# A change to a kernel

A Trainium2 kernel in raw Bass. Each change is traced through the code before it is run; then its result is given, and at the end why.

## The inputs

From the reference program:

~~~python
D_MODEL = 1024
BATCH = 1
SEQ = 1024
DEPTH = 2
DEC_BATCH = 8
DEC_SEQ = 4
PAST_LEN = 4096
PAGE_SIZE = 128
HEAD_DIM = 64
N_HEADS_A = 8
N_HEADS_B = 8
N_KV_B = 2
GQA_GROUP = N_HEADS_B // N_KV_B
DILATED_GROUPS = ((128, 1), (512, 4), (2048, 16))
WIN_A = max(w for w, _ in DILATED_GROUPS)
WIN_B = 128
BLOCK = 128
ROT_DIM = HEAD_DIM // 4
ROPE_THETA = 500000.0
EPS = 1e-6
SCALE = HEAD_DIM ** -0.5
W_A = N_HEADS_A * HEAD_DIM
W_B = N_HEADS_B * HEAD_DIM
W_KVB = N_KV_B * HEAD_DIM
MIX_WIDTH = W_A + W_B
IN_COLS = 3 * W_A + W_B + 2 * W_KVB
SPLITS = (W_A, 2 * W_A, 3 * W_A, 3 * W_A + W_B, 3 * W_A + W_B + W_KVB)
D_FF = -(-8 * D_MODEL // (3 * 256)) * 256
kernel_name = "hymba_dilated_swa_sink_decoder_step"
_drawn_inputs = setup_inputs
def setup_inputs(seed: int = 0) -> dict:
    key = jax.random.key(seed)
    ks = jax.random.split(key, 18)
    f32 = jnp.float32
    la = min(WIN_A, PAST_LEN)
    lb = min(WIN_B, PAST_LEN)
    nrm = lambda k, shape, scale=1.0: scale * jax.random.normal(k, shape, f32)
    gain = lambda k, shape: 1.0 + 0.02 * jax.random.normal(k, shape, f32)
    return {
        "x_prompt": nrm(ks[0], (BATCH, SEQ, D_MODEL)),
        "x_sample": nrm(ks[1], (DEC_BATCH, DEC_SEQ, D_MODEL)),
        "cache_a": nrm(ks[2], (DEPTH, DEC_BATCH, la, 2, N_HEADS_A, HEAD_DIM)),
        "cache_b": nrm(ks[3], (DEPTH, DEC_BATCH, lb, 2, N_KV_B, HEAD_DIM)),
        "attn_norm": gain(ks[4], (DEPTH, D_MODEL)),
        "w_in": nrm(ks[5], (DEPTH, D_MODEL, IN_COLS), D_MODEL ** -0.5),
        "q_norm_a": gain(ks[6], (DEPTH, HEAD_DIM)),
        "k_norm_a": gain(ks[7], (DEPTH, HEAD_DIM)),
        "q_norm_b": gain(ks[8], (DEPTH, HEAD_DIM)),
        "k_norm_b": gain(ks[9], (DEPTH, HEAD_DIM)),
        "sinks_b": nrm(ks[10], (DEPTH, N_HEADS_B)),
        "out_norm_a": gain(ks[11], (DEPTH, W_A)),
        "out_norm_b": gain(ks[12], (DEPTH, W_B)),
        "w_out": nrm(ks[13], (DEPTH, MIX_WIDTH, D_MODEL), MIX_WIDTH ** -0.5),
        "ffn_norm": gain(ks[14], (DEPTH, D_MODEL)),
        "w_gate_up": nrm(ks[15], (DEPTH, D_MODEL, 2 * D_FF), D_MODEL ** -0.5),
        "w_down": nrm(ks[16], (DEPTH, D_FF, D_MODEL), D_FF ** -0.5),
    }
def setup_inputs(seed=0):
    import zlib
    import numpy as np
    out = dict(_drawn_inputs(seed))
    spreads = {}
    factors = {'q_norm_a': 3.937,
     'k_norm_a': 3.351,
     'q_norm_b': 4.147,
     'k_norm_b': 3.182,
     'sinks_b': 2.727,
     'out_norm_a': 3.779,
     'out_norm_b': 3.805,
     'ffn_norm': 3.801}
    for name, (base, spread) in spreads.items():
        noise = np.random.default_rng([zlib.crc32(name.encode()), seed]).standard_normal(out[name].shape)
        drawn = base * np.exp(spread * noise) if base else spread * noise
        out[name] = __import__('jax').numpy.asarray(drawn.astype(out[name].dtype))
    for name, factor in factors.items():
        out[name] = (out[name] * factor).astype(out[name].dtype)
    return out
~~~

## The kernel

This version passes the check below. Parts that the changes do not touch are left out, as marked.

~~~python
from contextlib import ExitStack
import math
import numpy as np
import concourse.bass as bass
from concourse import mybir
F32 = mybir.dt.float32
F32R = mybir.dt.float32r
ACT = mybir.ActivationFunctionType
ALU = mybir.AluOpType
AX = mybir.AxisListType
ds = bass.ds
P = 128
D = 1024
DC = D // P
SEQ = 1024
QT = SEQ // P
DEPTH = 2
NB, TS = 8, 4
NS = NB * TS
T = SEQ + NS
NW = 3
W = T // NW
HD = 64
HA, HB, KVB = 8, 8, 2
NP = HA // 2
LA, LB = 2048, 128
PAST = 4096
FF = 2816
FI = FF // (2 * P)
# ... lines 30 to 40 left out
GQA, GKA, GQB, GKB, GATT, GFFN, GOUT = 0, 1, 2, 3, 4, 12, 20
NG = 28
# ... lines 43 to 79 left out
def trunk(nc, x_prompt, x_sample, cache_a, cache_b, attn_norm, w_in, q_norm_a, k_norm_a, q_norm_b,
# ... lines 81 to 85 left out
    with ExitStack() as ctx:
# ... lines 87 to 89 left out
        def sem(name):
            return ctx.enter_context(nc.semaphore(name))
        class Signal:
            def __init__(self, name, per_layer, starts=0):
                self.sem, self.per_layer, self.starts = sem(name), per_layer, starts
            def at(self, layer, count):
                return layer * self.per_layer + count + self.starts
        ident = tensor(ctx, "ident", [P, P])
# ... lines 98 to 103 left out
        gains_all = tensor(ctx, "gains_all", [P, DEPTH * NG])
# ... lines 105 to 108 left out
        xm = tensor(ctx, "xm", [P, DC, T])
# ... lines 110 to 133 left out
        xy_tile = [kt_all[:, i, 0:SEQ] for i in range(1 + NP)] + [v_all[:, i].rearrange("p j n -> p (j n)") for i in range(NP)]
# ... lines 135 to 175 left out
        sq0 = tensor(hidden, "sq0", [P, 4, W])
        acc0 = tensor(hidden, "acc0", [P, T])
        hidden.close()
        dense.close()
        ps = ctx.enter_context(nc.psum_tensor("ps", [P, 8, 512], F32))
        ident_in = sem("ident_in")
        consts_in = sem("consts_in")
        eps_set = sem("eps_set")
        x_tile_in = [sem(f"x_tile_in{i}") for i in range(QT + 1)]
# ... lines 185 to 191 stand in the diff
        N_GAINS = 8 + 6 * DEPTH
        gains_in = sem("gains_in")
        gains_now = Signal("gains_now", 2)
# ... lines 195 to 201 stand in the diff
        sq_added = Signal("sq_added", 4 + DC - 1)
        sq_summed = Signal("sq_summed", 4)
# ... lines 204 to 297 left out
        f_raw_in = [Signal(f"f_raw_in{j}", 16 * FI) for j in range(3)]
        f_hi_ready = Signal("f_hi_ready", 3 * FI)
        f_split = Signal("f_split", 3 * FI, starts=1)
        HID = 2 * NW
        DOWN = NW * DC
        hid = Signal("hid", HID * FI, starts=1)
        silued = Signal("silued", HID * FI)
        gated = Signal("gated", HID * FI, starts=1)
        act_hi = Signal("act_hi", HID * FI)
# ... lines 307 to 316 stand in the diff
        def banks(b):
            return ps[:, b:b + NW, 0:W]
        def rows_of(t):
            return P if t < QT else NS
# ... lines 321 to 332 left out
        def _(sp):
            for signal in (w_split, rope, o_split, f_split, hid, gated, downed, ffn_added, act_lo, *o_done, *o_added):
                sp.sem_inc(signal.sem, 1)
            def x_load(t):
                src = x_prompt[0, t * P:(t + 1) * P, :] if t < QT else x_sample.rearrange("b t d -> (b t) d")
                sp.dma_start(xy_tile[t][0:rows_of(t), :], src).then_inc(x_tile_in[t], 16)
            sp.dma_start(ident[:], c_ident).then_inc(ident_in, 16)
            sp.dma_start(ones[:], c_ones).then_inc(ident_in, 16)
            for t in range(QT + 1):
# ... lines 342 to 345 left out
                                 ).then_inc(arrived.sem, 16)
# ... lines 347 to 361 stand in the diff
                                 ).then_inc(gains_in, 16)
# ... lines 363 to 370 stand in the diff
                def w_load(u, col):
                    sp.wait_ge(w_split.sem, w_split.at(l, u))
# ... lines 373 to 378 stand in the diff
                    sp.sem_inc(waits_alone, 1)
                    sp.dma_start(layer(new_a_p)[:, 0, :, 0].rearrange(
                        "l (j q) h d -> q (l j) (h d)", q=P)[:, :, p * P:(p + 1) * P],
                        stage[:, 0:SEQ].rearrange("p (j n) -> p j n", j=QT)).then_inc(k_out.sem, 16)
                def v_store(p):
                    sp.wait_ge(v_kept.sem, v_kept.at(l, 6 + 3 * p))
                    sp.sem_inc(waits_alone, 1)
                    sp.dma_start(layer(new_a_p)[:, 0, :, 1].rearrange(
# ... lines 387 to 403 left out
                def k_load(b):
                    arrived, rows = k_in[b % 2].sem, layer(cache_a)[:, b:b + 1, :, 0]
# ... lines 406 to 425 left out
                for dst, src in ((mask_s, c_mask_s), (mask_t, c_mask_t), (pick, c_pick), (fold, c_fold)):
                    sp.dma_start(dst[:], src).then_inc(masks_in.sem, 16)
                sp.dma_start(layer(new_b_p)[:, 0, :, 1].rearrange("l t h d -> (l t) (h d)"),
                             v_all[:, 0, QT - 1, :]).then_inc(v_out.sem, 16)
# ... lines 430 to 436 left out
                for kv in range(2):
                    sp.dma_start(layer(new_a_s)[:, :, LA - TS:LA, kv].rearrange("l b t h d -> (l b) t (h d)"),
                                 kv_rows[:, kv, 0:NP, :].rearrange("q c n -> q (c n)")).then_inc(rows_out.sem, 16)
                    sp.dma_start(layer(new_b_s)[:, :, LB - TS:LB, kv].rearrange("l b t h d -> (l b) t (h d)"),
# ... lines 441 to 450 left out
                sp.wait_ge(rows_out.sem, rows_out.at(l, 64))
# ... lines 452 to 458 stand in the diff
                    sp.dma_start(raw[:, 0:NP, :], wo[:, 0:WA].rearrange(
                        "l (c p) n -> p (l c) n", p=P)).then_inc(o_raw_in[i].sem, 16)
                    for hh in range(2):
                        sp.dma_start(raw[hh * HD:(hh + 1) * HD, NP:DC, :],
                                     wo[:, WA + NP * hh * HD:WA + NP * (hh + 1) * HD].rearrange(
                                         "l (c p) n -> p (l c) n", p=HD)).then_inc(o_raw_in[i].sem, 16)
                o_load(0, 0)
                o_load(1, 1)
                for i in range(2):
                    sp.wait_ge(hf_ready.sem, hf_ready.at(l, 12 + 4 * i))
                    sp.sem_inc(waits_alone, 1)
                    sp.dma_start(xm[:, i * NP:(i + 1) * NP, :].rearrange("p c t -> p (c t)"),
                                 x_spill[:, i * NP * T:(i + 1) * NP * T]).then_inc(x_back[i].sem, 16)
                with sp.Fori(1, DC // 2) as dd:
# ... lines 473 to 478 left out
                with sp.Fori(0, FI) as f:
                    for j in range(3):
                        before = 3 * f + j if j == 0 else 3 * f + j - 1
                        sp.wait_ge(f_split.sem, f_split.at(l, before))
                        sp.sem_inc(waits_alone, 1)
                        if j < 2:
                            sp.dma_start(f_raw[j % 2][:].rearrange("p (c n) -> p c n", c=DC),
                                         layer(w_gate_up)[:, :, ds(j * FF + f * 2 * P, 2 * P)].rearrange(
                                             "l (c p) n -> p (l c) n", p=P)).then_inc(f_raw_in[j].sem, 16)
                        else:
                            sp.dma_start(f_raw[0][:].rearrange("p (a n) -> p a n", a=2),
                                         layer(w_down)[:, ds(f * 2 * P, 2 * P), :].rearrange(
                                             "l (a p) n -> p (l a) n", p=P)).then_inc(f_raw_in[j].sem, 16)
                if l + 1 < DEPTH:
# ... lines 493 to 501 stand in the diff
        @block.gpsimd
        def _(pool):
            nc.gpsimd.memset(eps[:], EPS).then_inc(eps_set, 1)
            def split(l, k, raw_in, raw_count, hi_ready_, split_, raw, hi, lo):
# ... lines 506 to 509 left out
                pool.sem_inc(waits_alone, 1)
# ... lines 511 to 527 stand in the diff
                    nc.gpsimd.memset(z, 0.0).then_inc(zeroed.sem, 1)
                    pool.wait_ge(zeroed.sem, zeroed.at(l, n + 1))
# ... lines 530 to 537 left out
                for p in range(NP - 1):
# ... lines 539 to 542 left out
                    for m in range(2):
                        values = xm[:, p + NP * m, 0:SEQ]
                        nc.gpsimd.tensor_tensor(sq_pairs[m][:, p], values, values, ALU.mult
                                                ).then_inc(pair_squared.sem, 1)
                    if p >= 1:
                        for m in range(2):
                            pool.wait_ge(pair_squared.sem, pair_squared.at(l, done + m + 1))
# ... lines 550 to 556 stand in the diff
                split_o(0, 0)
                split_o(1, 0)
                with pool.Fori(1, DC // 2) as dd:
# ... lines 560 to 563 left out
                def split_f(f, j):
                    pool.wait_ge(f_hi_ready.sem, f_hi_ready.at(l, 3 * f + j + 1))
                    pool.sem_inc(waits_alone, 1)
                    nc.gpsimd.tensor_tensor(f_lo[j][:], f_raw[j % 2][:], f_hi[j][:].bitcast(F32), ALU.subtract
                                            ).then_inc(f_split.sem, 1)
                with pool.Fori(0, NB) as b:
# ... lines 570 to 576 left out
                                   ).then_inc(cache_out.sem, 16)
                    split_f(b, 2)
# ... lines 579 to 585 stand in the diff
                        k = n * (DC - 1) + d - 1
                        if d >= 2:
                            pool.wait_ge(x_added.sem, x_added.at(l, k))
                            pool.sem_inc(waits_alone, 1)
                        piece = acc0[:, n * W:(n + 1) * W]
# ... lines 591 to 599 stand in the diff
                    act.wait_ge(x_tile_turned, 2 * t + g + 1)
                    w = rows_of(t)
                    nc.scalar.activation(xm[:, 4 * g:4 * g + 4, t * P:t * P + w],
                                         ps[:, (2 * t + g) % 8, :].rearrange("p (c n) -> p c n", c=4)[:, :, 0:w],
                                         ACT.Copy).then_inc(x_tile_kept, 1)
            def norm_square(l, c, i, sq):
# ... lines 606 to 608 left out
                chunk = xm[:, c, :] if isinstance(c, int) else xm[:, ds(c, 1), :].rearrange("p c t -> p (c t)")
                nc.scalar.activation(to[:, 0:T], chunk, ACT.Square).then_inc(sq_ready.sem, 1)
# ... lines 611 to 618 left out
            def norm_hi(l, k, hf, hi):
                first, n, before, width = NORMS[k]
# ... lines 621 to 628 stand in the diff
                norm_log(l, 0, banks(5))
                norm_roots(l, 0, banks(5))
                norm_hi(l, 0, hf1, h_hi)
                def head_squares(unit, bank, r):
                    act.wait_ge(projected.sem, projected.at(l, unit + 1))
                    act.wait_ge(rope.sem, rope.at(l, r))
                    nc.scalar.activation(pieces(t_buf[1][:, 0:T]), banks(bank), ACT.Square).then_inc(head_sq.sem, 1)
                def roots_of_heads(n, bank):
                    act.wait_ge(head_summed.sem, head_summed.at(l, n + 1))
                    nc.scalar.activation(pieces(t_buf[1][:, 0:T]), banks(bank), ACT.Ln, scale=1.0 / HD,
                                         bias=eps[:, 0:1]).then_inc(head_root.sem, 1)
                    act.wait_ge(head_root.sem, head_root.at(l, 2 * n + 1))
                    nc.scalar.activation(t_buf[1][:, 0:T], t_buf[1][:, 0:T], ACT.Exp, scale=-0.5
                                         ).then_inc(head_root.sem, 1)
                def stage_v(unit, n):
# ... lines 644 to 646 left out
                    nc.scalar.activation(pieces(stage[:]), banks(0 if n else 3), ACT.Copy).then_inc(v_staged.sem, 1)
                def keep_k(n, bank, rows):
# ... lines 649 to 656 left out
                    nc.scalar.activation(rows, ps[0:NS, bank, 384:512], ACT.Copy).then_inc(k_kept.sem, 1)
                act.wait_ge(projected.sem, projected.at(l, 1))
                act.wait_ge(lo_ready.sem, lo_ready.at(l, 8))
                nc.scalar.activation(pieces(t_buf[1][:, 0:T]), banks(0), ACT.Square).then_inc(head_sq.sem, 1)
# ... lines 661 to 664 left out
                act.dma_start(new_b_p[ds(l, 1), 0, :, 0].rearrange("l t h d -> (l t) (h d)"),
                              stage[:, (QT - 1) * P:QT * P]).then_inc(k_out.sem, 16)
# ... lines 667 to 682 left out
                def keep_probs(d):
                    for g in groups_of[d, 0]:
# ... lines 685 to 688 left out
                        nc.scalar.activation(pt[:, g % 4, 0:(b - a) * P], ps[:, 0 + g % 2, 0:(b - a) * P],
                                             ACT.Copy).then_inc(pt_ready[0].sem, 1)
# ... lines 691 to 714 left out
                def sample():
# ... lines 716 to 720 left out
                    for b in range(NB):
# ... lines 722 to 745 left out
                        nc.scalar.activation(pt_s[:, 0:4, :].rearrange("p c (r k) -> p c r k", r=NP),
                                             ps[:, sample_bank(n), :].rearrange("p (c r k) -> p c r k", c=4, r=NP
                                                                                )[:, :, :, 0:2 * TS],
                                             ACT.Copy).then_inc(s_read[n % 2].sem, 1)
# ... lines 750 to 755 left out
                        nc.scalar.activation(rows_s[:], ps[:, sample_bank(n), :], ACT.Copy).then_inc(s_read[n % 2].sem, 1)
# ... lines 757 to 767 left out
                for d in range(-2, ND + 1):
# ... lines 769 to 775 left out
                        softmax(d + 1, 1)
                    for _ in range(FILL[2 * (d + 2) + 1]):
# ... lines 778 to 784 stand in the diff
                    nc.scalar.activation(sq_few[:, m], xm[:, m * NP:(m + 1) * NP, SEQ:T], ACT.Square
                                         ).then_inc(sq_ready.sem, 1)
# ... lines 787 to 792 left out
                def round_weights(j, f):
                    act.wait_ge(f_raw_in[j].sem, f_raw_in[j].at(l, 16 * (f + 1)))
                    if j < 2:
                        act.wait_ge(hid.sem, hid.at(l, HID * f))
                    else:
                        act.wait_ge(downed.sem, downed.at(l, DOWN * f))
                    nc.scalar.activation(f_hi[j][:], f_raw[j % 2][:], ACT.Copy).then_inc(f_hi_ready.sem, 1)
# ... lines 800 to 814 left out
                def hidden_piece(f, k):
                    a, n = divmod(k, NW)
                    act.wait_ge(hid.sem, hid.at(l, HID * f + k + 1))
                    act.wait_ge(act_lo.sem, act_lo.at(l, HID * f + max(k - 1, 0)))
                    nc.scalar.activation(silu[:, k % 2, :], ps[:, 2 * (k % 2), 0:W], ACT.Silu
                                         ).then_inc(silued.sem, 1)
                    act.wait_ge(gated.sem, gated.at(l, HID * f + k + 1))
                    act.wait_ge(downed.sem, downed.at(l, DOWN * f))
                    nc.scalar.activation(a_hi[:, a, n * W:(n + 1) * W], silu[:, k % 2, :], ACT.Copy
                                         ).then_inc(act_hi.sem, 1)
                with act.Fori(0, FI - 1) as f:
                    hidden_piece(f, 0)
                    hidden_piece(f, 1)
                    round_weights(2, f)
                    for k in range(2, HID):
                        hidden_piece(f, k)
                    round_weights(0, f + 1)
                    round_weights(1, f + 1)
                for k in range(HID):
# ... lines 834 to 849 stand in the diff
            def add_tile(t):
# ... lines 851 to 857 stand in the diff
            def add_squares(l, c, sq, acc):
                dve.wait_ge(sq_ready.sem, sq_ready.at(l, 4 + c + 1))
# ... lines 860 to 862 left out
                nc.vector.tensor_tensor(acc[:, 0:T], acc[:, 0:T], sq[:, 0:T], ALU.add).then_inc(sq_added.sem, 1)
            def norm_chunks(l, k, gain, hf, bank, hi, lo):
                first, n, before, width = NORMS[k]
                dve.wait_ge(rs_spread.sem, rs_spread.at(l, k + 1))
                for c in range(n + 1):
                    if c < n:
                        if before + c >= 2:
                            dve.wait_ge(lo_ready.sem, lo_ready.at(l, before + c - 1))
                        nc.vector.scalar_tensor_tensor(pieces(hf[c % 2][:]), pieces(xm[:, first + c, :]),
                                                       gains[:, gain + first + c:gain + first + c + 1], banks(bank),
                                                       ALU.mult, ALU.mult).then_inc(hf_ready.sem, 1)
                    if c >= 1:
                        dve.wait_ge(hi_ready.sem, hi_ready.at(l, before + c))
# ... lines 876 to 883 stand in the diff
                nc.vector.tensor_copy(gains[:], gains_all[:, ds(l * NG, NG)]).then_inc(gains_now.sem, 1)
# ... lines 885 to 887 left out
                def roped(unit, bank, gain, sign, r, root):
# ... lines 889 to 900 left out
                    nc.vector.tensor_tensor(t_buf[0][:], t_buf[0][:], t_buf[2][:], ALU.add).then_inc(rope.sem, 1)
                    dve.wait_ge(head_root.sem, head_root.at(l, 2 * root + 2))
                    dve.wait_ge(rope.sem, rope.at(l, r + 5))
                def k_rope(unit, bank, gain, r, root, kt):
                    roped(unit, bank, gain, 1.0, r, root)
                    nc.vector.tensor_tensor(kt, t_buf[0][:], t_buf[1][:, 0:T], ALU.mult).then_inc(rope.sem, 1)
                def q_rope(unit, bank, gain, r, root, q, rows):
                    roped(unit, bank, gain, -1.0, r, root)
                    nc.vector.tensor_tensor(q, t_buf[0][:, 0:SEQ], t_buf[1][:, 0:SEQ], ALU.mult).then_inc(rope.sem, 1)
                    for hh in range(2):
                        half = slice(hh * HD, (hh + 1) * HD)
# ... lines 912 to 938 left out
                def mask_and_min(d, c):
# ... lines 940 to 943 left out
                    for hh in range(2):
# ... lines 945 to 958 left out
                        nc.vector.tensor_tensor_reduce(probs_of(d, hh)[:, a:a + w], ps[:, 3 + k % 3, 0:w], mask, SCALE,
                                                       before, ALU.add, ALU.min, final).then_inc(masked.sem, 1)
# ... lines 961 to 980 left out
                def min_near(b):
# ... lines 982 to 984 left out
                    nc.vector.tensor_tensor_reduce(p_s[:, 0:WIN], ps[:, bank, :], mask_s[:, 0:WIN], SCALE, 3e38,
                                                   ALU.add, ALU.min, st_s[:, 0:1]).then_inc(s_read[n % 2].sem, 1)
# ... lines 987 to 1016 left out
                def add_sinks(p):
                    dve.wait_ge(sink_exped.sem, sink_exped.at(l, 2 * p + 2))
                    window = sum_p[:, 32 * p:32 * p + 32].rearrange("p (i m h) -> p m h i", m=2, h=2)[:, 1]
                    nc.vector.tensor_tensor(window, window, sink_p[:], ALU.add).then_inc(sums_ready.sem, 1)
# ... lines 1021 to 1030 left out
                def sample():
# ... lines 1032 to 1034 left out
                    nc.vector.reduce_sum(st_s[0:NS, 10:11], p_s[0:NS, 0:HB], AX.X).then_inc(sink_s.sem, 1)
# ... lines 1036 to 1047 left out
                    for b in range(NB):
# ... lines 1049 to 1101 left out
                        for hh in range(2):
                            half = slice(hh * HD, (hh + 1) * HD)
# ... lines 1104 to 1128 left out
                        keep_probs(d)
                next(beside, None)
# ... lines 1131 to 1137 stand in the diff
                    nc.vector.tensor_tensor(hf2[m][:, 0:SEQ], sq_pairs[m][:, 0], sq2[m][:, 0:SEQ], ALU.add
                                            ).then_inc(sq_added.sem, 1)
                    dve.wait_ge(sq_ready.sem, sq_ready.at(l, 2 * m + 2))
                    nc.vector.reduce_sum(hf2[m][:, SEQ:T], sq_few[:, m].rearrange("p c n -> p n c"), AX.X
                                         ).then_inc(sq_added.sem, 1)
                dve.wait_ge(sq_summed.sem, sq_summed.at(l, 3))
                norm_chunks(l, 1, GOUT, hf2, 5, g_hi, g_lo)
                norm_chunks(l, 2, GOUT, hf2, 5, g_hi, g_lo)
                def add_mixed(dd, i):
                    dve.wait_ge(o_done[i].sem, o_done[i].at(l, dd + 1))
                    chunk = pieces(xm[:, ds(2 * dd + i, 1), :].rearrange("p c t -> p (c t)"))
                    nc.vector.tensor_tensor(chunk, chunk, banks(3 * i), ALU.add).then_inc(o_added[i].sem, 1)
# ... lines 1150 to 1156 left out
                dve.sem_inc(waits_alone, 1)
                with dve.Fori(1, DC // 2) as dd:
# ... lines 1159 to 1165 stand in the diff
                        nc.vector.tensor_tensor(silu[:, k % 2, :], silu[:, k % 2, :], ps[:, 2 * (k % 2) + 1, 0:W],
                                                ALU.mult).then_inc(gated.sem, 1)
                        dve.wait_ge(act_hi.sem, act_hi.at(l, HID * f + k + 1))
                        nc.vector.tensor_tensor(a_lo[:, a, n * W:(n + 1) * W], silu[:, k % 2, :],
                                                a_hi[:, a, n * W:(n + 1) * W].bitcast(F32), ALU.subtract
                                                ).then_inc(act_lo.sem, 1)
                    for n in range(NW):
                        for d in range(DC):
                            dve.wait_ge(downed.sem, downed.at(l, DOWN * f + n * DC + d + 1))
# ... lines 1175 to 1187 stand in the diff
            for t in range(QT + 1):
                pe.wait_ge(x_tile_in[t], 16)
                w = rows_of(t)
                for g in range(2):
                    if 2 * t + g >= 8:
                        pe.wait_ge(x_tile_kept, 2 * t + g - 7)
                    for c in range(4):
                        mm = pe.transpose(ps[:, (2 * t + g) % 8, c * P:c * P + w],
                                          xy_tile[t][0:w, (4 * g + c) * P:(4 * g + c + 1) * P], ident[0:w, 0:w])
                    mm.then_inc(x_tile_turned, 1)
# ... lines 1198 to 1211 stand in the diff
                def project(u, slot, bank, ns):
                    pe.wait_ge(w_split.sem, w_split.at(l, u + 1))
                    for n in ns:
                        mm = product(pe, ps[:, bank + n, 0:W], lambda a, c: (w_hi, w_lo)[a][:, slot, c, :],
                                     lambda a, c: (h_hi, h_lo)[a][:, c, n * W:(n + 1) * W], DC)
                    if NW - 1 in ns:
                        mm.then_inc(projected.sem, 1)
                def sum_heads(bank, n, r):
                    pe.wait_ge(head_sq.sem, head_sq.at(l, n + 1))
                    pe.wait_ge(rope.sem, rope.at(l, r + 1))
                    for c in range(NW):
                        mm = pe.matmul(ps[:, bank + c, 0:W], blocks[:], t_buf[1][:, c * W:(c + 1) * W],
                                       start=True, stop=True)
                    mm.then_inc(head_summed.sem, 1)
                def turn(src, rest, done):
                    for g in range(2):
                        for c in range(4):
                            mm = pe.transpose(ps[:, 6 + g, c * P:(c + 1) * P],
                                              src[:, (4 * g + c) * P:(4 * g + c + 1) * P], ident[:])
                        mm.then_inc(done.sem, 1)
                    pe.transpose(ps[0:NS, rest, 384:512], src[:, SEQ:T], ident[:]).then_inc(done.sem, 1)
# ... lines 1233 to 1283 left out
                def score(d, c):
# ... lines 1285 to 1288 left out
                    for hh in range(2):
                        half = slice(hh * HD, (hh + 1) * HD)
# ... lines 1291 to 1307 left out
                def mix(d):
# ... lines 1309 to 1314 left out
                    for c in range(len(tiles)):
                        for hh in range(2):
                            half = slice(hh * HD, (hh + 1) * HD)
# ... lines 1318 to 1365 left out
                def sample():
# ... lines 1367 to 1375 left out
                    pe.transpose(ps[:, bank, 0:P], k_last[0][:], ident[:]).then_inc(s_filled.sem, 1)
# ... lines 1377 to 1483 left out
                        turn_probs(d, 1)
# ... lines 1485 to 1491 stand in the diff
                pe.wait_ge(rs_logged.sem, rs_logged.at(l, 3))
                for c in range(DC):
                    pe.wait_ge(lo_ready.sem, lo_ready.at(l, 8 + c + 1))
                    for i, n in ((0, 0), (0, 1), (0, 2), (1, 0), (1, 1)):
                        mm = product(pe, ps[:, 3 * i + n, 0:W], lambda a, _: (f_hi, f_lo)[a][2][:, i * D + c * P:i * D + (c + 1) * P],
                                     lambda a, _: (g_hi, g_lo)[a][:, c, n * W:(n + 1) * W], 1,
# ... lines 1498 to 1500 left out
                product(pe, ps[:, 5, 0:W], lambda a, c: (f_hi, f_lo)[a][2][:, D + c * P:D + (c + 1) * P],
                        lambda a, c: (g_hi, g_lo)[a][:, c, 2 * W:3 * W], DC).then_inc(o_done[1].sem, 1)
# ... lines 1503 to 1513 left out
                def hidden_chunk(k, c):
                    a, n = divmod(k, NW)
                    for j in range(2):
                        mm = product(pe, ps[:, 2 * (k % 2) + j, 0:W],
                                     lambda h, _: (f_hi, f_lo)[h][j][:, c * 2 * P + a * P:c * 2 * P + (a + 1) * P],
                                     lambda h, _: (g_hi, g_lo)[h][:, c, n * W:(n + 1) * W], 1,
                                     start=(c == 0), stop=(c == DC - 1))
                    return mm
                def hidden_piece(f, k):
                    pe.wait_ge(gated.sem, gated.at(l, HID * f + max(k - 1, 0)))
# ... lines 1524 to 1530 stand in the diff
                        for d in range(DC):
                            x = n * DC + d
                            pe.wait_ge(ffn_added.sem, ffn_added.at(l, DOWN * f + max(x - 3, 0)))
                            product(pe, ps[:, 4 + x % 4, 0:W],
# ... lines 1535 to 1540 stand in the diff
                    for k in range(2):
                        mm = hidden_chunk(k, c)
                        if c == DC - 1:
                            mm.then_inc(hid.sem, 1)
# ... lines 1545 to 1565 stand in the diff
         (DEPTH, NB, LA, 2, HA, HD), (DEPTH, NB, LB, 2, KVB, HD)]
# ... lines 1567 to 1580 left out
~~~

## The check

Each version is built for the chip and then run in the instruction-level simulator with its race detector on. The run must end, and the outputs must be finite and agree with the reference within bounds. A version can fail by a data race, a semaphore race, a deadlock, NaN or inf, wrong values, a read of memory that it has not written, or a refusal by the build. The simulator fills memory that was never written with NaN and refuses most reads of bytes that still belong to an earlier tile.

## Change 1, to the kernel above

~~~diff
--- before.py
+++ after.py
@@ -185,7 +185,8 @@
         x_tile_turned = sem("x_tile_turned")
         x_tile_kept = sem("x_tile_kept")
         y_tile_turned = sem("y_tile_turned")
-        y_tile_kept = sem("y_tile_kept")
+        y_kept_act = sem("y_kept_act")
+        y_kept_dve = sem("y_kept_dve")
         y_tile_out = sem("y_tile_out")
         met = sem("met")
         waits_alone = sem("waits_alone")
@@ -195,7 +196,9 @@
         spilled = Signal("spilled", 16)
         zeroed = Signal("zeroed", 2)
         x_tile_squared = sem("x_tile_squared")
-        x_added = Signal("x_added", (DC - 1) * NW, starts=QT + 1)
+        x_tile_added = sem("x_tile_added")
+        x_added = Signal("x_added", (DC - 1) * (NW - 1))
+        x_last_added = Signal("x_last_added", DC - 1)
         x_squared = Signal("x_squared", DC * NW)
         pair_squared = Signal("pair_squared", 2 * (2 * NP - 3))
         sq_ready = Signal("sq_ready", 4 + DC)
@@ -307,10 +310,9 @@
         act_lo = Signal("act_lo", HID * FI, starts=1)
         downed = Signal("downed", DOWN * FI, starts=1)
         ffn_added = Signal("ffn_added", DOWN * FI, starts=1)
-        MEETS = 2
-        def meet(eng, layer, k):
+        def meet(eng, layer):
             eng.drain().then_inc(met, 1)
-            eng.wait_ge(met, 5 + layer * 5 * MEETS + 5 * (k + 1))
+            eng.wait_ge(met, 5 * (layer + 1))
             eng.sem_inc(waits_alone, 1)
         def pieces(ap):
             return ap.rearrange("p (n w) -> p n w", n=NW)
@@ -347,15 +349,6 @@
             w_first(0)
             for dst, src in ((blocks, c_blocks), (cos, c_cos), (sin, c_sin), (mask_a, c_mask_a), (mask_b, c_mask_b)):
                 sp.dma_start(dst[:], src).then_inc(consts_in, 16)
-            for hh in range(2):
-                half = slice(hh * HD, (hh + 1) * HD)
-                by_layer = gains_all[half, :].rearrange("p (l g) -> p l g", l=DEPTH)
-                for g, src in ((GQA, q_norm_a), (GKA, k_norm_a), (GQB, q_norm_b), (GKB, k_norm_b)):
-                    sp.dma_start(by_layer[:, :, g], src.rearrange("l p -> p l")).then_inc(gains_in, 16)
-                for l in range(DEPTH):
-                    sp.dma_start(by_layer[:, l, GOUT + NP:GOUT + 2 * NP],
-                                 out_norm_b[l, hh * NP * HD:(hh + 1) * NP * HD].rearrange(
-                                     "(c p) -> p c", p=HD)).then_inc(gains_in, 16)
             for l in range(DEPTH):
                 for g, src, n in ((GATT, attn_norm, DC), (GFFN, ffn_norm, DC), (GOUT, out_norm_a, NP)):
                     sp.dma_start(gains_all[:, l * NG + g:l * NG + g + n], src[l].rearrange("(c p) -> p c", p=P)
@@ -363,8 +356,6 @@
                 sp.dma_start(sinks_all[:, l * HB:(l + 1) * HB], sinks_b[l:l + 1].broadcast_to((P, HB))
                              ).then_inc(gains_in, 16)
             sp.wait_ge(x_tile_kept, 2 * (QT + 1))
-            sp.drain().then_inc(met, 1)
-            sp.wait_ge(met, 5)
             for l in range(DEPTH):
                 def layer(ap):
                     return ap[ds(l, 1)]
@@ -373,6 +364,9 @@
                     sp.sem_inc(waits_alone, 1)
                     sp.dma_start(w_raw[:], layer(w_in)[:, :, ds(col, P)].rearrange(
                         "l (c p) n -> p (l c) n", p=P)).then_inc(w_raw_in.sem, 16)
+                if l >= 1:
+                    sp.wait_ge(ffn_added.sem, ffn_added.at(l - 1, DOWN * FI))
+                    sp.sem_inc(waits_alone, 1)
                 sp.dma_start(x_spill, xm[:].rearrange("p c t -> p (c t)")).then_inc(spilled.sem, 16)
                 def k_store(p):
                     sp.wait_ge(k_kept.sem, k_kept.at(l, 6 + 3 * p))
@@ -452,7 +446,7 @@
                 sp.sem_inc(waits_alone, 1)
                 sp.wait_ge(v_out.sem, v_out.at(l, 16 * (1 + NP)))
                 sp.sem_inc(waits_alone, 1)
-                meet(sp, l, 0)
+                meet(sp, l)
                 def o_load(i, u):
                     raw = f_raw[i][:, 0:D].rearrange("p (c n) -> p c n", c=DC)
                     wo = layer(w_out)[:, :, ds(u * P, P)]
@@ -493,9 +487,10 @@
                     sp.wait_ge(f_split.sem, f_split.at(l, 3 * FI))
                     sp.sem_inc(waits_alone, 1)
                     w_first(l + 1)
-                meet(sp, l, 1)
             for t in range(QT + 1):
-                sp.wait_ge(y_tile_kept, 2 * (t + 1))
+                sp.wait_ge(y_kept_act, 2 * (t + 1) if t < 5 else t + 6)
+                if t >= 5:
+                    sp.wait_ge(y_kept_dve, t - 4)
                 dst = y_prompt[0, t * P:(t + 1) * P, :] if t < QT else y_sample.rearrange("b t d -> (b t) d")
                 sp.dma_start(dst, xy_tile[t][0:rows_of(t), :]).then_inc(y_tile_out, 16)
             sp.wait_ge(y_tile_out, 16 * (QT + 1))
@@ -511,17 +506,18 @@
                 nc.gpsimd.tensor_tensor(lo, raw, hi.bitcast(F32), ALU.subtract).then_inc(split_.sem, 1)
             for t in range(QT + 1):
                 if t >= 2:
-                    pool.wait_ge(x_added.sem, t - 1)
+                    pool.wait_ge(x_tile_added, t - 1)
                 pool.wait_ge(x_tile_kept, 2 * (t + 1))
                 pool.sem_inc(waits_alone, 1)
                 tile = xm[:, :, t * P:t * P + rows_of(t)]
                 nc.gpsimd.tensor_tensor(sq_tile[t % 2][:, :, 0:rows_of(t)], tile, tile, ALU.mult
                                         ).then_inc(x_tile_squared, 1)
-            pool.drain().then_inc(met, 1)
-            pool.wait_ge(met, 5)
             for l in range(DEPTH):
                 def split_w(k, raw_count, slot):
                     split(l, k, w_raw_in, raw_count, w_hi_ready, w_split, w_raw[:], w_hi[:, slot], w_lo[:, slot])
+                if l >= 1:
+                    pool.wait_ge(hid.sem, hid.at(l - 1, HID * FI))
+                    pool.sem_inc(waits_alone, 1)
                 split_w(0, 16, 0)
                 split(l, 1, w_second_in, 16, w_hi_ready, w_split, w_second, w_hi[:, 1], w_lo[:, 1])
                 for n, z in enumerate((q_rows_a[:], q_rows_b[:])):
@@ -550,7 +546,7 @@
                             pool.sem_inc(waits_alone, 1)
                             nc.gpsimd.tensor_tensor(sq_pairs[m][:, 0], sq_pairs[m][:, 0], sq_pairs[m][:, p], ALU.add
                                                     ).then_inc(pair_squared.sem, 1)
-                meet(pool, l, 0)
+                meet(pool, l)
                 def split_o(i, dd):
                     split(l, 2 * dd + i, o_raw_in[i], 48 * (dd + 1), o_hi_ready, o_split,
                           f_raw[i][:, 0:D], f_hi[2][:, i * D:(i + 1) * D], f_lo[2][:, i * D:(i + 1) * D])
@@ -579,7 +575,7 @@
                 with pool.Fori(NB, FI) as f:
                     for j in range(3):
                         split_f(f, j)
-                for n in range(NW):
+                for n in range(NW - 1 if l + 1 < DEPTH else 0):
                     for d in range(1, DC):
                         pool.wait_ge(x_squared.sem, x_squared.at(l, n * DC + d + 1))
                         pool.sem_inc(waits_alone, 1)
@@ -591,9 +587,17 @@
                         nc.gpsimd.tensor_tensor(piece, piece, sq0[:, k % 4, :], ALU.add).then_inc(x_added.sem, 1)
                 pool.wait_ge(cache_out.sem, cache_out.at(l, 16 * 2 * NB))
                 pool.sem_inc(waits_alone, 1)
-                meet(pool, l, 1)
         @block.scalar
         def _(act):
+            for hh in range(2):
+                half = slice(hh * HD, (hh + 1) * HD)
+                by_layer = gains_all[half, :].rearrange("p (l g) -> p l g", l=DEPTH)
+                for g, src in ((GQA, q_norm_a), (GKA, k_norm_a), (GQB, q_norm_b), (GKB, k_norm_b)):
+                    act.dma_start(by_layer[:, :, g], src.rearrange("l p -> p l")).then_inc(gains_in, 16)
+                for l in range(DEPTH):
+                    act.dma_start(by_layer[:, l, GOUT + NP:GOUT + 2 * NP],
+                                  out_norm_b[l, hh * NP * HD:(hh + 1) * NP * HD].rearrange(
+                                      "(c p) -> p c", p=HD)).then_inc(gains_in, 16)
             act.wait_ge(eps_set, 1)
             for t in range(QT + 1):
                 for g in range(2):
@@ -621,8 +625,6 @@
                 for c in range(n):
                     act.wait_ge(hf_ready.sem, hf_ready.at(l, before + c + 1))
                     nc.scalar.activation(hi[:, first + c, :], hf[c % 2][:], ACT.Copy).then_inc(hi_ready.sem, 1)
-            act.drain().then_inc(met, 1)
-            act.wait_ge(met, 5)
             for l in range(DEPTH):
                 if l == 0:
                     nc.scalar.preload_act_table_set("natural_log_exp_and_others")
@@ -778,7 +780,7 @@
                         next(beside)
                 next(beside, None)
                 sum_sinks(NP - 1)
-                meet(act, l, 0)
+                meet(act, l)
                 for m in range(2):
                     nc.scalar.activation(sq2[m][:, 0:SEQ], xm[:, m * NP + NP - 1, 0:SEQ], ACT.Square
                                          ).then_inc(sq_ready.sem, 1)
@@ -834,16 +836,25 @@
                     hidden_piece(FI - 1, k)
                     if k == 1:
                         round_weights(2, FI - 1)
-                nc.scalar.preload_act_table_set("natural_log_exp_and_others")
-                for n in range(NW):
+                if l + 1 < DEPTH:
+                    nc.scalar.preload_act_table_set("natural_log_exp_and_others")
+                for n in range(NW if l + 1 < DEPTH else 0):
                     for d in range(DC):
                         act.wait_ge(ffn_added.sem, ffn_added.at(l, DOWN * (FI - 1) + n * DC + d + 1))
                         k = n * (DC - 1) + d - 1
                         if d >= 1 and k >= 4:
-                            act.wait_ge(x_added.sem, x_added.at(l, k - 3))
+                            if k - 4 < (DC - 1) * (NW - 1):
+                                act.wait_ge(x_added.sem, x_added.at(l, k - 3))
+                            else:
+                                act.wait_ge(x_last_added.sem, x_last_added.at(l, k - 3 - (DC - 1) * (NW - 1)))
                         to = acc0[:, n * W:(n + 1) * W] if d == 0 else sq0[:, k % 4, :]
                         nc.scalar.activation(to, xm[:, d, n * W:(n + 1) * W], ACT.Square).then_inc(x_squared.sem, 1)
-                meet(act, l, 1)
+            for h in [*range(10), *range(10, 2 * (QT + 1), 2)]:
+                act.wait_ge(y_tile_turned, h + 1)
+                t, g, w = h // 2, h % 2, rows_of(h // 2)
+                bank = h % 4 if h < 10 else h - 10
+                nc.scalar.activation(xy_tile[t][0:w, g * 512:(g + 1) * 512], ps[0:w, bank, :], ACT.Copy
+                                     ).then_inc(y_kept_act, 1)
         @block.vector
         def _(dve):
             swap = [(i + ROT // 2) % ROT if i < ROT else i for i in range(32)]
@@ -851,7 +862,7 @@
                 w = rows_of(t)
                 dve.wait_ge(x_tile_squared, t + 1)
                 nc.vector.reduce_sum(acc0[:, t * P:t * P + w], sq_tile[t % 2][:, :, 0:w].rearrange("p c n -> p n c"),
-                                     AX.X).then_inc(x_added.sem, 1)
+                                     AX.X).then_inc(x_tile_added, 1)
             for t in range(QT):
                 add_tile(t)
             add_tile(QT)
@@ -876,8 +887,6 @@
                         nc.vector.tensor_tensor(lo[:, first + c - 1, :], hf[(c - 1) % 2][:],
                                                 hi[:, first + c - 1, :].bitcast(F32), ALU.subtract
                                                 ).then_inc(lo_ready.sem, 1)
-            dve.drain().then_inc(met, 1)
-            dve.wait_ge(met, 5)
             for l in range(DEPTH):
                 dve.wait_ge(consts_in, 16 * 5)
                 dve.wait_ge(gains_in, 16 * N_GAINS)
@@ -1131,7 +1140,7 @@
                 add_sinks(NP - 1)
                 for _ in spread(NP - 1):
                     pass
-                meet(dve, l, 0)
+                meet(dve, l)
                 dve.wait_ge(pair_squared.sem, pair_squared.at(l, 2 * (2 * NP - 3)))
                 for m in range(2):
                     dve.wait_ge(sq_ready.sem, sq_ready.at(l, 2 * m + 1))
@@ -1159,7 +1168,15 @@
                     for i in range(2):
                         add_mixed(dd, i)
                 norm_chunks(l, 3, GFFN, hf2, 5, g_hi, g_lo)
-                with dve.Fori(0, FI) as f:
+                def add_last(d):
+                    dve.wait_ge(x_squared.sem, x_squared.at(l, (NW - 1) * DC + d + 1))
+                    if d >= 2:
+                        dve.wait_ge(x_last_added.sem, x_last_added.at(l, d - 1))
+                        dve.sem_inc(waits_alone, 1)
+                    k = (NW - 1) * (DC - 1) + d - 1
+                    piece = acc0[:, (NW - 1) * W:T]
+                    nc.vector.tensor_tensor(piece, piece, sq0[:, k % 4, :], ALU.add).then_inc(x_last_added.sem, 1)
+                def turn(f, squared):
                     for k in range(HID):
                         a, n = divmod(k, NW)
                         dve.wait_ge(silued.sem, silued.at(l, HID * f + k + 1))
@@ -1175,13 +1192,17 @@
                             xs = xm[:, d, n * W:(n + 1) * W]
                             nc.vector.tensor_tensor(xs, xs, ps[:, 4 + (n * DC + d) % 4, 0:W], ALU.add
                                                     ).then_inc(ffn_added.sem, 1)
-                meet(dve, l, 1)
-            for t in range(QT + 1):
-                for g in range(2):
-                    dve.wait_ge(y_tile_turned, 2 * t + g + 1)
-                    w = rows_of(t)
-                    nc.vector.tensor_copy(xy_tile[t][0:w, g * 512:(g + 1) * 512],
-                                          ps[0:w, (2 * t + g) % 8, :]).then_inc(y_tile_kept, 1)
+                            if squared and n == NW - 1 and d >= 2:
+                                add_last(d - 1)
+                    if squared:
+                        add_last(DC - 1)
+                with dve.Fori(0, FI - 1) as f:
+                    turn(f, False)
+                turn(FI - 1, l + 1 < DEPTH)
+            for t in range(5, QT + 1):
+                dve.wait_ge(y_tile_turned, 2 * t + 2)
+                w = rows_of(t)
+                nc.vector.tensor_copy(xy_tile[t][0:w, 512:1024], ps[0:w, 2 * t - 9, :]).then_inc(y_kept_dve, 1)
         @block.tensor
         def _(pe):
             pe.wait_ge(ident_in, 32)
@@ -1198,14 +1219,16 @@
             def sum_squares(l, k, acc):
                 first, n, before, width = NORMS[k]
                 if k == 0:
-                    pe.wait_ge(x_added.sem, x_added.at(l, 0))
+                    if l == 0:
+                        pe.wait_ge(x_tile_added, QT + 1)
+                    else:
+                        pe.wait_ge(x_added.sem, x_added.at(l, 0))
+                        pe.wait_ge(x_last_added.sem, x_last_added.at(l, 0))
                 else:
                     pe.wait_ge(sq_added.sem, sq_added.at(l, ADDS[k] + (2 if k < 3 else DC - 1)))
                 for n in range(NW):
                     mm = pe.matmul(ps[:, SUM_BANK[k] + n, 0:W], ones[:], acc[:, n * W:(n + 1) * W], start=True, stop=True)
                 mm.then_inc(sq_summed.sem, 1)
-            pe.drain().then_inc(met, 1)
-            pe.wait_ge(met, 5)
             for l in range(DEPTH):
                 sum_squares(l, 0, acc0)
                 pe.wait_ge(consts_in, 16 * 5)
@@ -1485,7 +1508,7 @@
                 next(beside, None)
                 for _ in spread(NP - 1):
                     pass
-                meet(pe, l, 0)
+                meet(pe, l)
                 sum_squares(l, 1, hf2[0])
                 sum_squares(l, 2, hf2[1])
                 pe.wait_ge(o_split.sem, o_split.at(l, 2))
@@ -1524,7 +1547,18 @@
                     for c in range(DC):
                         mm = hidden_chunk(k, c)
                     mm.then_inc(hid.sem, 1)
-                def down_pieces(f):
+                def turn_out(t):
+                    pe.wait_ge(ffn_added.sem, ffn_added.at(l, DOWN * (FI - 1) + DC * (1 + min((t + 1) * P - 1, T - 1) // W)))
+                    w = rows_of(t)
+                    for g in range(2):
+                        h = 2 * t + g
+                        if h >= 4:
+                            pe.wait_ge(y_kept_act, min(h - 3, 10))
+                        bank = h % 4 if h < 10 else h - 10
+                        for c in range(4):
+                            mm = pe.transpose(ps[0:w, bank, c * P:(c + 1) * P], xm[:, 4 * g + c, t * P:t * P + w], ident[:])
+                        mm.then_inc(y_tile_turned, 1)
+                def down_pieces(f, last=False):
                     pe.wait_ge(f_split.sem, f_split.at(l, 3 * f + 3))
                     for n in range(NW):
                         pe.wait_ge(act_lo.sem, act_lo.at(l, HID * f + NW + n + 1))
@@ -1535,6 +1569,9 @@
                                     lambda h, c: (f_hi, f_lo)[h][2][:, c * D + d * P:c * D + (d + 1) * P],
                                     lambda h, c: (a_hi, a_lo)[h][:, c, n * W:(n + 1) * W], 2
                                     ).then_inc(downed.sem, 1)
+                            if last and x in (DC + 3, 2 * DC + 3):
+                                for t in ((0, 1), (2, 3, 4))[n - 1]:
+                                    turn_out(t)
                 pe.wait_ge(f_split.sem, f_split.at(l, 2))
                 for c in range(DC):
                     pe.wait_ge(lo_ready.sem, lo_ready.at(l, 16 + c + 1))
@@ -1545,21 +1582,18 @@
                 for k in range(2, HID):
                     hidden_piece(0, k)
                 down_pieces(0)
-                with pe.Fori(1, FI) as f:
+                with pe.Fori(1, FI - 1) as f:
                     pe.wait_ge(f_split.sem, f_split.at(l, 3 * f + 2))
                     for k in range(HID):
                         hidden_piece(f, k)
                     down_pieces(f)
-                meet(pe, l, 1)
-            for t in range(QT + 1):
-                w = rows_of(t)
-                for g in range(2):
-                    if 2 * t + g >= 8:
-                        pe.wait_ge(y_tile_kept, 2 * t + g - 7)
-                    for c in range(4):
-                        mm = pe.transpose(ps[0:w, (2 * t + g) % 8, c * P:(c + 1) * P],
-                                          xm[:, 4 * g + c, t * P:t * P + w], ident[:])
-                    mm.then_inc(y_tile_turned, 1)
+                pe.wait_ge(f_split.sem, f_split.at(l, 3 * FI - 1))
+                for k in range(HID):
+                    hidden_piece(FI - 1, k)
+                down_pieces(FI - 1, l + 1 == DEPTH)
+                if l + 1 == DEPTH:
+                    for t in range(5, QT + 1):
+                        turn_out(t)
 _INS = ["x_prompt", "x_sample", "cache_a", "cache_b", "attn_norm", "w_in", "q_norm_a", "k_norm_a", "q_norm_b",
         "k_norm_b", "sinks_b", "out_norm_a", "out_norm_b", "w_out", "ffn_norm", "w_gate_up", "w_down"]
 _OUTS = [(1, SEQ, D), (NB, TS, D), (DEPTH, 1, SEQ, 2, HA, HD), (DEPTH, 1, LB, 2, KVB, HD),
~~~

### Trace

1. Hunks in order.
- Semaphores: `y_tile_kept` splits into `y_kept_act` and `y_kept_dve`; `x_added` becomes `x_tile_added`, `x_added` (14 per layer) and `x_last_added` (7 per layer).
- `meet` loses its index and counts 5 per layer; the start barrier and the end-of-layer barrier go, on all five engines.
- The `gains_all` DMAs for the head norms and `out_norm_b` move from SP to the scalar queue.
- SP: `x_spill` of layer 1 waits on `ffn_added`; the output stores wait on the two new semaphores.
- Pool: `x_tile_added` at the start, a wait on `hid` in layer 1, square adds only for n = 0, 1 and only in layer 0.
- Act: squares only in layer 0, then output copies of halves 0..9, 10, 12, 14, 16.
- DVE: `add_last` for n = 2, last trip peeled, copies of halves 11, 13, 15, 17.
- PE: `sum_squares` waits, `turn_out` inside the last `down_pieces`, last trip peeled; `xm` goes to PSUM banks 0..3, later 0..7.

2. `gains_in`: act issues 2 * (4 + 2) = 12 DMAs and SP issues 2 * (3 + 1) = 8. `N_GAINS` = 8 + 12 = 20, and the only printed wait takes the whole 320. The scalar queue may issue DMAs, as `new_b_p` already does. The count agrees.

3. `meet`: layer 0 waits for 5 and layer 1 for 10. Each engine increments once per layer, so no engine reaches its second increment before the first group is complete.

4. Does the missing start barrier expose PSUM? `sum_squares(0, 0, acc0)` waits `x_tile_added` at 9. Each of those DVE sums waits on a pool square, and the last square waits `x_tile_kept` at 18. All act reads of the eight banks are therefore over before PE writes again. Whether `sq_tile` shares bytes with weight buffers is decided in lines left out.

5. Square sums in layer 0. For n = 2, k runs 14..20 with slot k % 4. At k = 17 act waits `x_added` 14, so piece 13 has been added. At k = 18 it waits `x_last_added.at(l, 1)`, so piece 14 has left slot 2. At k = 20 it waits for 3, so piece 16 has left slot 0. `add_last(1)` waits `x_squared` 18, which covers d = 0 and d = 1. From d = 2 on, the `x_last_added` wait closes the same-engine read after write that the Trainium skill's VectorE page warns about.

6. Can `add_last` deadlock? After `ffn_added` for d = 2, DVE runs `add_last(1)`. Act needs `ffn_added` up to d = 1, already given, and `x_added` 11 from pool, which depends on n = 0, 1 squares only. For d = 7, act needs `x_last_added` 3, given earlier. There is no cycle. In layer 1, PE waits 14 and 7, which equal what layer 0 produced.

7. Layer 0 into layer 1. SP waits for the last `ffn_added` before `x_spill`. That DVE add follows the last `downed`, so PE has finished its layer 0 reads. Act comes to layer 1 after its final square, which waits on the same last add. Pool's `w_lo` write also needs `w_hi_ready`. DVE may still be reading `sq0` then; whether `w_hi` shares bytes with `sq0` stands in the left-out allocation.

8. Act tables: layer 0 reloads the log/exp set before its squares, which serves layer 1. After the last layer only `ACT.Copy` runs, and the Trainium skill's ScalarE page says copy is in every set.

9. `turn_out` and column coverage. (t + 1) * 128 - 1 over 352 gives group 0 for t = 0, 1, group 1 for t = 2, 3, 4, and group 2 for t = 5..8. The waits are for 8, 16 and 24 adds of the last trip. The calls sit at x = 11 and x = 19. By then PE has issued pieces 0..11 or 0..19, so DVE can reach 8 or 16. The wait can be met.

10. First use of banks 0..3 by h = 0..3. The last hidden piece, k = 5, is read from bank 2 by act and bank 3 by DVE. `act_lo` at n = 1 covers only k = 4. Is k = 5 over? `ffn_added` of 8 comes from DVE after its whole k loop, and its k = 5 multiply waited `silued`. Both reads precede, so this closes.

11. Reuse of the banks, half by half. The lines are `pe.wait_ge(y_kept_act, min(h - 3, 10))` and `bank = h % 4 if h < 10 else h - 10`.
- h = 4, bank 0: previous user h = 0, waits 1. Enough.
- h = 8, bank 0: previous user h = 4, waits 5. Enough.
- h = 9, bank 1: previous user h = 5, waits 6. Enough.
- h = 10, bank 0: previous user h = 8. The act copy of h = 8 is the ninth `y_kept_act` increment, and the wait is min(7, 10) = 7.
- h = 11, bank 1: previous user h = 9, the tenth increment, and the wait is 8.
- h = 12, bank 2: previous user h = 6, needs 7, waits 9. h = 13, bank 3: previous user h = 7, needs 8, waits 10. Both enough.
- h = 14..17, banks 4..7: previous readers are the DVE adds, all counted by the wait for 24 adds.

12. Does anything else order act's copy of h = 8 before PE's transpose of h = 10? Between them PE does down pieces x = 20..23, which wait on `ffn_added` from DVE. In layer 1 `turn(FI - 1, False)` skips `add_last`, so DVE waits on act only for `silued` and `act_hi`, both before the output copies. Act's copies come last in its stream and report only through `y_kept_act`. SP waits on that semaphore but signals nothing to PE. The barrier that once stood there is gone. So act's read of bank 0 (h = 8) and PE's write of bank 0 (h = 10) are unordered, and so are bank 1 for h = 9 and h = 11. The PSUM page names a TensorE write against a ScalarE read on one bank and quadrant as a collision.

13. Would timing hide it? The four down pieces between give act time to catch up, so values may well come out right. That is a length of time, not an edge.

14. Stores: t < 5 waits 2(t + 1). For t = 5, 11 act copies and 1 DVE copy; for t = 8, 14 and 4. Act makes 10 + 4 and DVE makes 4. DVE's bank 2t - 9 equals h - 10 for h = 2t + 1. These agree. Whether `kt_all` shares bytes with buffers live in the last `down_pieces` cannot be read from the printed lines.

15. Weighing. The missing order on banks 0 and 1 at h = 10 and h = 11 exists on every schedule, because the wait values are short by two. The aliasing questions in steps 4, 7 and 14 remain unseen and would also show as races. No count leads to a hang. The forecast is a data race on PSUM bank 0 between act's copy of half 8 and PE's transpose of half 10; the main doubt is whether the detector flags accesses that are apart in time.

Verdict before the run: it fails with a data race (chance of passing: 14 in 100).

### Result

The version failed with a data race.

~~~text
PsumBankConflict: PSUM bank conflict (core 0): PE WRITE(ps) and the earlier Activation READ(ps) both use PSUM bank 0, partitions 0-31, and nothing orders them: the earlier instruction is Activation instruction #1177 and engine PE is only synchronized with Activation instructions through #1175.
Prior Instruction I-3617 : ACT Activation wait:S[y_tile_turned]>=9 out=[dt.float32@kt_all_set+4224:[[5280, 128], [1, 512]]] in=[dt.float32@ps_set:[[4096, 128], [1, 512]], 0, 1, 0] func=ActivationFunctionType.Copy  update:S[y_kept_act]++1
Current Instruction I-20032 :  PE Matmult wait:S[y_kept_act]>=7 out=[dt.float32@ps_set:[[4096, 128], [1, 128]]] in=[dt.float32@ident_set:[[128, 128], [1, 128]], dt.float32@xm_set+640:[[8448, 128], [1, 128]]] start_tensor_calc=True stop_tensor_calc=True is_transpose=True tile_size=(128, 128) tile_position=(0, 0) 
~~~

## Trying a fix

Steps 11 and 12 found this fault: Activation #1177 is the copy of half 8 (`y_tile_turned` >= 9), and PE's `y_kept_act` >= 7 covers only half 6, #1175. Halves 10 and 11 need counts 9 and 10, which `h - 1` gives both.

~~~diff
--- before.py
+++ after.py
@@ -1554,5 +1554,5 @@
                         h = 2 * t + g
                         if h >= 4:
-                            pe.wait_ge(y_kept_act, min(h - 3, 10))
+                            pe.wait_ge(y_kept_act, h - 3 if h < 10 else min(h - 1, 10))
                         bank = h % 4 if h < 10 else h - 10
                         for c in range(4):
~~~

Half 10 now waits for the ninth act copy and half 11 for the tenth, so banks 0 and 1 are read before PE writes them; halves 12 to 17 wait for 10. Those ten copies need only halves 0 to 9 turned, so no cycle arises. The remaining risk is a later fault, hidden so far, where the `v_all` tiles or the stores share bytes with live buffers. That is moderate, since tiles 5 to 8 wait for all 24 adds. Chance of passing: 85 in 100.

The patched version passed the check.

The patched version passed, so the checker now finds order for halves 10 and 11 and no fault behind them; it was not run on a chip. The patch cures the fault. Halves 10 and 11 wait for exactly the count they need, and halves 12 to 17 add nothing beyond half 11's wait. No part of the change is given up. The bytes of the `v_all` tiles rest on left-out lines.

## Why change 1 failed

The rule, given by the message and the Trainium skill's PSUM page: two engines on one bank and quadrant must be ordered. Before the change, `(2 * t + g) % 8` went with a wait for `2 * t + g - 7`, exactly the previous user of the bank. The offset 3 fits only a ring of four banks, which ends at half 10.

A chip has the same missing edge. The PSUM page describes an error and wrong data if the accesses meet. Four down pieces lie between, so an actual collision is a matter of timing; not run.

The trace in hindsight. Step 11 decided it, and step 12 confirmed that no other edge exists; both hold. The message settles the pair at half 10 exactly; half 11 rests on the arithmetic. Steps 4, 7 and 14 left buffer sharing to omitted lines; the pass of the patched version shows only that the checker found no race there. Step 10's closing of banks 0 to 3 agrees with the failing run reaching half 10 before any report, and with the pass of the patched version, which adds no wait at halves 0 to 3.

To carry over. When a rotation of PSUM banks changes its period partway, find the previous user of each bank around the switch and compare the reader's semaphore count after that copy with the writer's wait, half by half.
